# A change to a kernel

A Trainium2 kernel in raw Bass. Each change is traced through the code before it is run; then its result is given, and at the end why.

## The inputs

From the reference program:

~~~python
D_MODEL = 1024
BATCH = 1
SEQ = 256
DEPTH = 1
HEAD_DIM = 64
DIL_GROUPS = ((128, 1), (512, 4), (2048, 16))
A_HEADS_PER_GROUP = 4
A_HEADS = A_HEADS_PER_GROUP * len(DIL_GROUPS)
A_OUT = A_HEADS_PER_GROUP * HEAD_DIM
B_HEADS = 4
B_V_DIM = 2 * HEAD_DIM
B_OUT = B_HEADS * B_V_DIM
C_HEADS = 4
C_OUT = C_HEADS * HEAD_DIM
IDX_HEADS = 8
IDX_DIM = 64
TOPK_MAX = 256
D_FF = 2816
NUM_BUCKETS = 32
MAX_DISTANCE = 2048
BIAS_HEADS = A_HEADS + B_HEADS + C_HEADS
Q_BLOCK = 128
RMS_EPS = 1e-6
A_QKV_COLS = 3 * A_HEADS * HEAD_DIM
B_QK_COLS = 4 * B_HEADS * HEAD_DIM
B_V_COLS = B_HEADS * B_V_DIM
C_COLS = C_HEADS * HEAD_DIM + 2 * HEAD_DIM
IDX_COLS = IDX_HEADS * IDX_DIM + IDX_DIM + IDX_HEADS
GATE_COLS = 3 * D_MODEL
N_IN = A_QKV_COLS + B_QK_COLS + B_V_COLS + C_COLS + IDX_COLS + GATE_COLS
CTX_LEN = 256
GRID_W = 64
HY_WIDTH = 512
HY_BANDS = 16
HY_EMB = 2 * HY_BANDS + 1
HY_FILTER_ORDER = 64
HY_DECAY_TARGET = 1e-2
HY_DECAY_SHORT = 0.3
HY_DECAY_LONG = 1.5
def setup_inputs(seed=0):
    out = dict(first_inputs(seed))
    for name, value in second_inputs(seed + 1).items():
        if name != "x":
            out[name + "_2"] = value
    return out
def setup_inputs(seed=0):
    import zlib
    import numpy as np
    out = dict(_drawn_inputs(seed))
    spreads = {}
    factors = {'diff_lambda': 3.464,
     'hy_conv_b_2': 3.187,
     'hy_ffn_b1_2': 4.201,
     'hy_ffn_b2_2': 2.736,
     'hy_freq_2': 7.518,
     'rw_ln_b_2': 7.163}
    for name, (base, spread) in spreads.items():
        noise = np.random.default_rng([zlib.crc32(name.encode()), seed]).standard_normal(out[name].shape)
        drawn = base * np.exp(spread * noise) if base else spread * noise
        out[name] = jnp.asarray(drawn.astype(out[name].dtype))
    for name, factor in factors.items():
        out[name] = (out[name] * factor).astype(out[name].dtype)
    return out
~~~

## The kernel

This version passes the check below. Parts that the changes do not touch are left out, as marked.

~~~python
import math
from contextlib import ExitStack
import concourse.bass as bass
import numpy as np
from concourse import mybir
P = 128
T = 256
TT = T // P
D = 1024
KC = D // P
D_FF = 2816
FC = D_FF // P
# ... lines 13 to 15 left out
A_HEADS, B_HEADS, C_HEADS, IDX_HEADS = 12, 4, 4, 8
# ... lines 17 to 33 left out
F32R = mybir.dt.float32r
AX_X = mybir.AxisListType.X
AX_XY = mybir.AxisListType.XY
# ... lines 37 to 42 stand in the diff
    def mark(self, name):
        self.first[name] = len(self.src)
    def add(self, n, src):
# ... lines 46 to 51 left out
    def rows(self, name, w):
        self.mark(name)
        chunks = w.rearrange("(k p) n -> p k n", p=P)
        for i in range(chunks.shape[1] // 2):
            self.add(WT, chunks[:, 2 * i:2 * i + 2, :])
# ... lines 57 to 62 left out
ROW_A = {n: sum(VEC_A_ROWS[:i]) for i, n in enumerate(VEC_A)}
ROW_B = {n: sum(VEC_B_ROWS[:i]) for i, n in enumerate(VEC_B)}
# ... lines 65 to 68 left out
        self.nc, self.ctx, self.phase, self.made = nc, ctx, phase, {}
# ... lines 70 to 78 left out
class Chain:
    def __init__(self, eng, sem):
        self.eng, self.sem, self.n = eng, sem, 0
    def __call__(self, ins):
        self.n += 1
        ins.then_inc(self.sem, 1)
        self.eng.wait_ge(self.sem, self.n)
# ... lines 86 to 88 left out
    def sync(self):
        self.eng.wait_ge(self.sem, self.n)
class G:
    pass
def load_tiles(g, sp, upto):
    st = g.stream
    while g.issued < min(upto, len(st.src)):
        i = g.issued
        if i >= R:
            sp.wait_ge(g.tiles_split, i - R + 1)
        n, src = st.src[i]
        dst = g.ring[:, i % R, 0:n]
        if len(src.shape) == 3:
            dst = dst.rearrange("p (k n) -> p k n", k=src.shape[1])
        sp.dma_start(dst, src).then_inc(g.tile_loaded[i % R], 16)
        g.issued += 1
def wait_tile(g, eng, i):
    eng.wait_ge(g.tile_loaded[i % R], 16 * (i // R + 1))
# ... lines 107 to 125 stand in the diff
    pe.wait_ge(g.tiles_split, s + 1)
    return [w[:, s % H, 0:n].rearrange("p (k n) -> p k n", k=k) for w in (g.whi, g.wlo)]
def wait_used(g, eng, i):
    eng.wait_ge(g.split_used, i + 1)
def with_splits(split, tiles, after):
    for k, i in enumerate(tiles):
        split(i)
        if k >= 2:
            after(k - 2)
    for k in range(max(0, len(tiles) - 2), len(tiles)):
        after(k)
# ... lines 137 to 140 left out
def rms_transposed(g, nc, S, src, dst, gain, shift):
    xn, ss, ps = g.xn, g.ss, g.ps
    def act(eng):
        for t in range(TT):
            nc.scalar.activation(xn[:, t], src[:, t], ACT.Square, accum_out=ss[:, t:t + 1]).then_inc(S["squares"], 1)
        eng.wait_ge(S["mean"], 1)
        nc.scalar.activation(ss[:, 4:6], ss[:, 2:4], ACT.Sqrt).then_inc(S["root"], 1)
    def dve(eng, ch):
        eng.wait_ge(S["squares"], TT)
        nc.vector.tensor_scalar(ss[:, 2:4], ss[:, 0:2], 1.0 / D, EPS, ALU.mult, ALU.add).then_inc(S["mean"], 1)
        eng.wait_ge(S["root"], 1)
# ... lines 152 to 154 left out
        for q in range(4):
            t, half = q // 2, q % 2
            eng.wait_ge(S["turned"], q + 1)
            pq = ps[:, q % 2, :].rearrange("p (k n) -> p k n", k=4)
            where = (slice(None), slice(4 * half, 4 * half + 4), slice(P * t, P * t + P))
# ... lines 160 to 165 left out
            eng.wait_ge(S["xt"], q + 1)
    def pe(eng):
        for q in range(4):
            t, half = q // 2, q % 2
            if half == 0:
                eng.wait_ge(S["normed"], t + 1)
            if q >= 2:
                eng.wait_ge(S["xt"], q - 1)
# ... lines 174 to 177 left out
        eng.wait_ge(S["xt"], 4)
# ... lines 179 to 226 left out
class Entry:
    order = [(0, 0), (1, 0), (0, 1), (1, 1)]
    def __init__(self, nc, g, S, src, gain, pair, first):
        self.nc, self.g, self.S, self.src, self.gain, self.pair, self.first = nc, g, S, src, gain, pair, first
# ... lines 231 to 243 left out
    def act(self, act):
        nc, g, S = self.nc, self.g, self.S
        split_hi(nc, g, act, self.first)
        for q in range(4):
            act.wait_ge(S["turned"], q + 1)
            for k in range(4):
                ps, gain, hi, lo = self.quarter(q, k)
# ... lines 251 to 257 left out
    def dve(self, dve):
        nc, g, S = self.nc, self.g, self.S
        split_lo(nc, g, dve, self.first)
        for q in range(4):
            dve.wait_ge(S["xt_hi"], q + 1)
            for k in range(4):
                ps, gain, hi, lo = self.quarter(q, k)
# ... lines 265 to 271 left out
def setup_phase(nc, g, I):
    with ExitStack() as ctx:
# ... lines 274 to 281 left out
        block = ctx.enter_context(nc.Block(no_gpsimd_drain=True))
# ... lines 283 to 295 left out
        def _(act):
            put_rows(act, VEC_A, VEC_A_ROWS, ROW_A, 0)
            for j, n in enumerate(("hy_freq_2", "hy_ffn_b1_2", "hy_ffn_b2_2")):
                act.dma_start(rows[HY64_ROW + j:HY64_ROW + j + 1, 0, 0:HD], I[n]).then_inc(S["rows"], 16)
                act.dma_start(rows[HY64_ROW + j:HY64_ROW + j + 1, 0, HD:P], I[n]).then_inc(S["rows"], 16)
            act.dma_start(wide[0:8], I["mod_b_2"][0:1, 3 * D:5 * D].rearrange("l (r n) -> (l r) n", n=T)).then_inc(S["rows"], 16)
            act.dma_start(wide[8:12], I["norm2_pre_2"].rearrange("l (r n) -> (l r) n", n=T)).then_inc(S["rows"], 16)
            act.dma_start(buckets[:, 0:BIAS_HEADS], I["rel_bias"]).then_inc(S["buckets"], 16)
            act.dma_start(buckets[:, BIAS_HEADS:], I["k_onehot"]).then_inc(S["buckets"], 16)
            act.dma_start(dmask[:], I["k_dmask"]).then_inc(S["buckets"], 16)
            act.dma_start(lamv[:, 0:256], I["diff_lambda"].rearrange("l a b -> l (a b)").to_broadcast([P, 256])
                          ).then_inc(S["lam"], 16)
            act.wait_ge(S["lamsum"], 1)
            nc.scalar.activation(lamv[:, 258:260], lamv[:, 256:258], ACT.Exp).then_inc(S["lamexp"], 1)
        @block.sync
        def _(sp):
            sp.dma_start(g.ident[:], I["k_ident"]).then_inc(S["ident"], 16)
            put_rows(sp, VEC_B, VEC_B_ROWS, ROW_B, 1)
            sp.dma_start(g.x[:], I["x"].rearrange("b (t p) d -> p (b t) d", p=P)).then_inc(S["x"], 16)
            load_tiles(g, sp, 2)
            load_tiles(g, sp, R)
            sp.dma_start(g.causal[:], I["k_causal"]).then_inc(g.bias_stored, 16)
            sp.wait_ge(S["x"], 16)
            sp.wait_ge(S["dbias"], 1)
            sp.dma_start(g.bias_dram, dbias[:]).then_inc(g.bias_stored, 16)
        @block.tensor
        def _(pe):
            pe.wait_ge(S["ident"], 16)
            pe.wait_ge(S["rows"], n_rows)
            nc.tensor.transpose(g.ps[:, 0, 0:NA], rows[0:NA, 0, :], g.ident[0:NA, 0:NA])
            for h in range(2):
                nc.tensor.transpose(g.ps[:, 3, 12 * h:12 * h + 12], paired(wide[:])[:, 0, h], g.ident[0:12, 0:12])
            nc.tensor.transpose(g.ps[:, 1, 0:NB], rows[0:NB, 1, :], g.ident[0:NB, 0:NB]).then_inc(S["cols"], 1)
            pe.wait_ge(S["buckets"], 48)
            nc.tensor.matmul(g.ps[0:BIAS_HEADS, 2, 0:DIST], buckets[:, 0:BIAS_HEADS], buckets[:, BIAS_HEADS:],
                             start=True, stop=True).then_inc(S["bias_ps"], 1)
        @block.vector
        def _(dve):
            ch = Chain(dve, S["dve"])
            nc.vector.memset(g.ones[:], 1.0)
            dve.wait_ge(S["cols"], 1)
            nc.vector.tensor_copy(g.va[:, 0:NA], g.ps[:, 0, 0:NA])
            nc.vector.tensor_copy(g.vb[:, 0:NB], g.ps[:, 1, 0:NB])
            nc.vector.tensor_copy(g.pairs[:].rearrange("p h r -> p (h r)"), g.ps[:, 3, 0:24])
# ... lines 340 to 347 left out
            ch(nc.vector.tensor_tensor(lamv[:, 260:261], lamv[:, 258:259], lamv[:, 259:260], ALU.subtract))
            ch(nc.vector.tensor_scalar(g.lam[:], lamv[:, 260:261], LAM_INIT, None, ALU.add))
LATE = 8
def ffn_phase(nc, g, name, gain_row, beside=None):
    with ExitStack() as ctx:
        S = Sems(nc, ctx, name)
        side = beside(S, ctx, name) if beside else None
        late = [ctx.enter_context(nc.sbuf_tensor(f"{name}_late_{part}", [P, LATE, T], F32R)) for part in ("hi", "lo")]
# ... lines 356 to 369 stand in the diff
        def hidden(m):
            f = 2 * m
            return [x[:, f:f + 2] for x in early] if f < FC - LATE else [x[:, f - FC + LATE:f - FC + LATE + 2] for x in late]
# ... lines 373 to 375 left out
        def _(sp):
            if side:
                side.start_loads(sp)
                for k in range(2 * pairs):
                    load_tiles(g, sp, first + k + R + 1)
                    side.load(sp, k)
                side.load_context(sp)
            load_tiles(g, sp, down0 + pairs + R)
            if side:
                side.store(sp)
        @block.tensor
        def _(pe):
            entry.pe(pe)
            for k in range(2 * pairs):
                m, u = k // 2, k % 2
                if side:
                    side.pe(pe, k)
                w = split_pair(g, pe, first + k, KC)
# ... lines 394 to 432 left out
        def _(act):
            entry.act(act)
            if side:
                side.act_start(act)
            def gate(k):
                if side:
                    side.act(act, k) if k < 2 * pairs else side.act_down(act, k - 2 * pairs)
                if k >= 2 * pairs or k % 2:
                    return
                m = k // 2
                act.wait_ge(S["scaled"], m + 1)
                nc.scalar.activation(silu[:, m % 2], silu[:, m % 2], ACT.Silu).then_inc(S["silu"], 1)
            with_splits(lambda i: split_hi(nc, g, act, i) if i >= first + 2 else None, tiles, gate)
            if side:
                side.act_end(act)
        @block.gpsimd
        def _(pool):
            if side:
                side.pool_start(pool)
            pool.wait_ge(S["rstd_copied"], 1)
            for m in range(pairs):
                if side and m == 5:
                    side.pool(pool)
                pool.wait_ge(S["silu"], m + 1)
                nc.gpsimd.tensor_tensor(both(silu[:, m % 2]), both(silu[:, m % 2]), per_token(rstd), ALU.mult).then_inc(S["weighed"], 1)
            if side:
                side.normed.pool(pool)
        @block.vector
        def _(dve):
# ... lines 462 to 469 left out
            def evacuate(k):
# ... lines 471 to 477 left out
                wait_used(g, dve, first + k)
# ... lines 479 to 484 left out
                hi, lo = (x.rearrange("p f t -> p (f t)") for x in hidden(m))
                ch(nc.vector.tensor_copy(hi, tmp[:]))
                nc.vector.tensor_tensor(lo, tmp[:], hi.bitcast(F32), ALU.subtract).then_inc(S["hid"], 1)
                dve.wait_ge(S["hid"], m + 1)
            with_splits(lambda i: split_lo(nc, g, dve, i) if i >= first + 2 else None, tiles, evacuate)
            wait_used(g, dve, down0 + pairs - 1)
# ... lines 491 to 494 left out
class Gates:
    def __init__(self, nc, g, S, pr, parts, i0, n):
        self.nc, self.g, self.S, self.pr, self.parts, self.i0, self.n = nc, g, S, pr, parts, i0, n
# ... lines 498 to 504 left out
    def hi(self, act, q):
        ring, (hi, lo) = self.weights(q)
        if q % 4 == 0:
            wait_tile(self.g, act, self.i0 + q // 4)
        if q >= 2:
            act.wait_ge(*self.sem_of("gate_used", self.g.split_used, q - 2))
        self.nc.scalar.copy(hi, ring).then_inc(self.sem_of("gate_hi", self.g.hi_done, q)[0], 1)
    def lo(self, pool, q):
        ring, (hi, lo) = self.weights(q)
        pool.wait_ge(*self.sem_of("gate_hi", self.g.hi_done, q))
        self.nc.gpsimd.tensor_tensor(lo, ring, hi.bitcast(F32), ALU.subtract
                                     ).then_inc(self.sem_of("gate_lo", self.g.tiles_split, q)[0], 1)
    def pe(self, pe, q):
        pe.wait_ge(*self.sem_of("gate_lo", self.g.tiles_split, q))
# ... lines 519 to 528 left out
    def copy_out(self, act, m):
        i = self.i0 + m
        wait_used(self.g, act, i)
        n = self.g.stream.src[i][0] // KC
        c0 = N_IN - 256 * (self.n - m) + (256 - self.g.stream.src[self.i0 + self.n - 1][0] // KC)
# ... lines 534 to 543 left out
def mixer_phase(nc, g):
    with ExitStack() as ctx:
        S = Sems(nc, ctx, "mix")
        def sb(name, shape):
            return ctx.enter_context(nc.sbuf_tensor(name, shape, F32))
        pr = sb("proj", [P, TT, N_IN])
        ps = g.ps
        in0 = g.stream.first["w_in"]
        n_all = g.stream.first["w_branch_a"] - in0
# ... lines 553 to 559 stand in the diff
            @block.sync
            def _(sp):
                load_tiles(g, sp, in0 + n_in + R)
            @block.tensor
            def _(pe):
                entry.pe(pe)
                for k in range(n_in):
                    if k >= 4:
                        pe.wait_ge(S1["copied"], k - 3)
                    column_product(nc, g, pe, in0 + k, ps[:, k % 4, :], entry if k == 0 else None)
            def copy_out(k):
# ... lines 571 to 574 left out
            def _(act):
                entry.act(act)
                act.wait_ge(S1["rstd"], 1)
                def copy(k):
                    wait_used(g, act, in0 + k)
                    dst, src = copy_out(k)
                    for t in range(TT):
                        ins = nc.scalar.activation(dst[:, t], src[:, t], ACT.Copy, scale=g.ss[:, 6 + t:7 + t])
                    ins.then_inc(S1["copied"], 1)
                with_splits(lambda i: split_hi(nc, g, act, i) if i >= in0 + 2 else None, tiles, copy)
            @block.vector
            def _(dve):
                entry.dve(dve)
                for i in tiles[2:]:
                    split_lo(nc, g, dve, i)
        mixer_attention(nc, g, pr, in0 + n_in, n_all - n_in)
        mixer_out(nc, g, pr)
def mixer_attention(nc, g, pr, gate0, n_gates):
    with ExitStack() as ctx:
# ... lines 594 to 599 left out
        parts = [ctx.enter_context(nc.sbuf_tensor(f"gate_{part}", [P, 2, WT // 4], F32R)) for part in ("whi", "wlo")]
        gates = Gates(nc, g, S, pr, parts, gate0, n_gates)
        with ExitStack() as inner:
# ... lines 603 to 605 left out
            block = inner.enter_context(nc.Block(no_gpsimd_drain=True))
# ... lines 607 to 610 left out
            def _(sp):
                skew = bass.AP(tensor=g.bias_dram.tensor, offset=0, ap=[[1, P], [DIST, BIAS_HEADS], [1, T]])
                sp.wait_ge(g.bias_stored, 32)
                sp.dma_start(g.bias[:], skew).then_inc(S1["skewed"], 16)
                sp.dma_start(flip[:], g.I["k_flip"]).then_inc(S1["skewed"], 16)
                load_tiles(g, sp, gate0 + 2 + R)
# ... lines 617 to 656 left out
            def _(pool):
                gates.lo(pool, 0)
                gates.lo(pool, 1)
                pool.wait_ge(S1["inverse"], 1)
                for n in (1, 3, 5):
                    nc.gpsimd.tensor_tensor(*scaled(n), ALU.mult).then_inc(S1["unit1"], 1)
                    if n == 1:
                        gates.lo(pool, 2)
                        gates.lo(pool, 3)
                for w in range(4, 10):
                    gates.lo(pool, w)
# ... lines 668 to 734 left out
def index_scores(nc, g, pr, qt, score, gates):
    with ExitStack() as ctx:
# ... lines 737 to 742 left out
        block = ctx.enter_context(nc.Block(no_gpsimd_drain=True))
        pairs = [(t, m) for t in range(TT) for m in range(IDX_HEADS // 2)]
        @block.sync
        def _(sp):
            load_tiles(g, sp, gates.i0 + 3 + R)
        @block.gpsimd
        def _(pool):
            for w in range(10, 14):
                gates.lo(pool, w)
        @block.tensor
        def _(pe):
            for i, (t, m) in enumerate(pairs):
                nk = causal_keys(t)[0]
                if i >= 2:
                    pe.wait_ge(S["relu"], i - 1)
                for u in range(2):
                    lo = HD * u
                    mm = nc.tensor.matmul(ps[:, 2 * (i % 2) + u, 0:nk], qt[lo:lo + HD, QI + m, P * t:P * t + P],
                                          qt[lo:lo + HD, QI + 4, 0:nk], start=True, stop=True)
                mm.then_inc(S["raw"], 1)
                if i in (1, 2, 5, 7):
                    gates.pe(pe, {1: 8, 2: 9, 5: 10, 7: 11}[i])
        @block.scalar
        def _(act):
            gates.copy_out(act, 1)
            for i, (t, m) in enumerate(pairs):
                nk = causal_keys(t)[0]
                if i in (3, 4, 7):
                    gates.hi(act, {3: 10, 4: 11, 7: 12}[i])
                act.wait_ge(S["raw"], i + 1)
                if i >= 2:
                    act.wait_ge(S["added"], 2 * (i - 1))
                b = 2 * (i % 2)
                nc.scalar.activation(relu[:, i % 2, :, 0:nk], ps[:, b:b + 2, 0:nk], ACT.Relu, scale=HD ** -0.5).then_inc(S["relu"], 1)
            gates.hi(act, 13)
# ... lines 778 to 816 left out
def softmax_units(nc, g, pr, qt, score, keep, gates):
    with ExitStack() as ctx:
# ... lines 819 to 830 left out
        block = ctx.enter_context(nc.Block(no_gpsimd_drain=True))
# ... lines 832 to 853 left out
        def _(sp):
            load_tiles(g, sp, gates.i0 + gates.n + R)
        @block.gpsimd
        def _(pool):
            for w in range(14, 4 * gates.n):
                gates.lo(pool, w)
        @block.tensor
        def _(pe):
            def scores(p):
# ... lines 863 to 865 left out
                for j in range(n):
                    for i in (2 * p, 2 * p + 1):
                        u, h, t = steps[i]
                        nk = causal_keys(t)[0]
                        cq, ck, lo = heads_of(u, h, j)
# ... lines 871 to 886 left out
            def outputs(i):
# ... lines 888 to 891 left out
                for j in range(n_turn[u]):
                    for kt in range(t + 1):
# ... lines 894 to 898 left out
                        first = n == 0 if joint else kt == 0
# ... lines 900 to 944 left out
        def _(dve):
# ... lines 946 to 978 left out
            def weights(i):
# ... lines 980 to 993 left out
                v.scalar_tensor_tensor(l0, l0, rden[:, i % 4, 0:1], l1, ALU.mult, ALU.subtract).then_inc(S["probs"], 1)
# ... lines 995 to 1070 left out
def turned_lo(nc, g, dve, S, pair, dst_name, n, bank0=0):
    for q in range(TT * n // 4):
        dve.wait_ge(S[dst_name + "_hi"], q + 1)
        lo, src = turned_place(g, pair[1], q, n, bank0)
        hi = turned_place(g, pair[0], q, n, bank0)[0]
        nc.vector.tensor_tensor(lo, src, hi.bitcast(F32), ALU.subtract).then_inc(S[dst_name], 1)
def mixer_out(nc, g, pr):
    with ExitStack() as ctx:
        S = Sems(nc, ctx, "mo")
# ... lines 1080 to 1086 stand in the diff
        br0 = g.stream.first["w_branch_a"]
        out0 = g.stream.first["w_out"]
        a, c, b0, b1 = range(br0, br0 + 4)
        block = ctx.enter_context(nc.Block(no_gpsimd_drain=True))
# ... lines 1091 to 1103 left out
        def _(sp):
            load_tiles(g, sp, out0 + 4 + R)
        @block.scalar
        def _(act):
# ... lines 1108 to 1121 left out
            split_hi(nc, g, act, a)
# ... lines 1123 to 1128 left out
            split_hi(nc, g, act, c)
# ... lines 1130 to 1145 left out
        def _(pool):
            for t in range(TT):
                pool.wait_ge(S["gated"], 3 + t)
                nc.gpsimd.tensor_tensor(y[:, t], y[:, t], tmp[:, t], ALU.add).then_inc(S["y_ac"], 1)
        @block.vector
        def _(dve):
            ch = Chain(dve, S["dve"])
            v = nc.vector
            def lo_o(q):
                dve.wait_ge(S["ot_hi"], q + 1)
                dst, from_ = turned_o(1, q)
                hi = turned_o(0, q)[0].bitcast(F32)
                if q >= 2:
                    v.scalar_tensor_tensor(dst, from_, dnorm, hi, ALU.mult, ALU.subtract).then_inc(S["ot"], 1)
                else:
                    v.tensor_tensor(dst, from_, hi, ALU.subtract).then_inc(S["ot"], 1)
# ... lines 1162 to 1168 left out
            def lo_y(q):
                dve.wait_ge(S["yt_hi"], q + 1)
                dst, from_ = turned_y(1, q)
                v.tensor_tensor(dst, from_, turned_y(0, q)[0].bitcast(F32), ALU.subtract).then_inc(S["yt"], 1)
# ... lines 1173 to 1261 left out
def token_product(nc, g, pe, lhs, i0, n_tiles, k0=0):
    for m in range(n_tiles):
        w = split_pair(g, pe, i0 + m, 2)
# ... lines 1265 to 1271 left out
def tile_product(nc, g, pe, lhs, i, t, k, first, last):
    w = split_pair(g, pe, i, 2)
    for c in range(2):
        for n in range(2):
            mm = product3(nc, g.ps[:, 4 + 2 * t + n, :], [x[:, k + c, P * t:P * t + P] for x in lhs],
                          [x[:, c, 512 * n:512 * n + 512] for x in w], first and c == 0, last and c == 1)
    return mm
def allocate(nc, ctx, g):
# ... lines 1280 to 1283 left out
    g.ring = sb("ring", [P, R, WT])
    g.ident, g.va, g.vb = sb("ident", [P, P]), sb("va", [P, NA]), sb("vb", [P, NB])
    g.ones, g.pairs = sb("ones", [P, T]), sb("pairs", [P, 2, 12])
    g.lam, g.ss = sb("lam", [P, 1]), sb("ss", [P, 8])
    g.x, g.xquarter = sb("x", [P, TT, D]), sb("xquarter", [P, 4, P])
    g.scale, g.shift = sb("scale", [P, 3, KC]), sb("shift", [P, 3, KC])
    g.tile_loaded = [ctx.enter_context(nc.semaphore(f"tile_loaded_{i}")) for i in range(R)]
# ... lines 1291 to 1296 stand in the diff
    def ffn(name):
        gate, up = I[f"{name}_w_gate"][0], I[f"{name}_w_up"][0]
        st.mark(name)
        for c in range(0, D_FF, 256):
            for w in (gate, up):
                st.add(WT, w[:, c:c + 256].rearrange("(k p) n -> p k n", p=P))
# ... lines 1303 to 1309 left out
def first_block(nc, g, I, ctx, dump=None):
# ... lines 1311 to 1344 left out
CH = 32
# ... lines 1346 to 1369 left out
class Modulation:
# ... lines 1371 to 1375 left out
        self.nc, self.g, self.I, self.S, self.ps = nc, g, I, S, g.ps
# ... lines 1377 to 1398 left out
        I, S = self.I, self.S
# ... lines 1400 to 1441 left out
    def pe(self, pe, k):
# ... lines 1443 to 1481 left out
        if self.SPEC <= k < self.SPEC + 4:
            j = k - self.SPEC
            pe.wait_ge(S["spectrum"], j + 1)
            for t in range(TT):
                side = self.fsum if j < 2 else self.fdiff
# ... lines 1487 to 1549 left out
    def act(self, act, k):
# ... lines 1551 to 1560 left out
        if self.TAPS <= k < self.TAPS + 4:
# ... lines 1562 to 1564 left out
            nc.scalar.activation(self.decay[:, t, HY_W * n:HY_W * n + HY_W], self.side(j), ACT.Abs).then_inc(S["abs"], 1)
    def side(self, j):
# ... lines 1567 to 1580 left out
    def dve(self, dve, ch, k):
# ... lines 1582 to 1595 left out
        if self.TAPS <= k < self.TAPS + 4:
# ... lines 1597 to 1601 left out
            v.tensor_tensor(self.side(j), ps[:, 7, :], self.decay[:, t, HY_W * n:HY_W * n + HY_W], ALU.mult).then_inc(S["tap"], 1)
# ... lines 1603 to 1637 left out
def feature_product(g, nc, pe, S, i0, n_chunks, x, banks=4, after={}):
# ... lines 1639 to 1653 left out
def wait_feature(g, eng, S, i0, n, last):
    if n % 2 or n == last:
        wait_used(g, eng, i0 + n // 2)
    else:
        eng.wait_ge(S["even_chunk"], n // 2 + 1)
# ... lines 1659 to 1670 left out
    def __init__(self, nc, g, I, S, sb, keys, banks, squares=None):
        self.nc, self.g, self.I, self.S, self.keys, self.banks = nc, g, I, S, keys, banks
# ... lines 1673 to 1713 left out
def context_phase(nc, g, I, z):
    with ExitStack() as ctx:
        S = Sems(nc, ctx, "ctx")
        def sb(name, shape):
            return ctx.enter_context(nc.sbuf_tensor(name, shape, F32))
# ... lines 1719 to 1725 stand in the diff
        @block.sync
        def _(sp):
            units.load(sp)
            load_tiles(g, sp, i0 + 5)
            load_lora(g, sp, I, 0)
            load_tiles(g, sp, i0 + 5 + R)
        @block.tensor
        def _(pe):
            feature_product(g, nc, pe, S, i0, 9, g.xt2, after={7: units.pe_sums, 8: units.pe_back})
        @block.gpsimd
        def _(pool):
            normed.pool(pool)
            pool.wait_ge(S["keys_mixed"], PAIRS)
            units.pool(pool)
        @block.scalar
        def _(act):
# ... lines 1742 to 1744 left out
            def copy_out(k):
                for n in range(2 * k, min(2 * k + 2, 9)):
                    wait_feature(g, act, S, i0, n, 8)
# ... lines 1748 to 1752 left out
                if k == 2:
                    act.wait_ge(S["keys_mixed"], PAIRS)
# ... lines 1755 to 1761 stand in the diff
            act.wait_ge(S["consts"], 96)
        @block.vector
        def _(dve):
            ch = Chain(dve, S["dve"])
            def mix(k):
# ... lines 1767 to 1779 left out
                if k == 3:
                    units.dve_sums(dve)
# ... lines 1782 to 1788 stand in the diff
        S = Sems(nc, ctx, "proj2")
        def sb(name, shape):
            return ctx.enter_context(nc.sbuf_tensor("pj_" + name, shape, F32))
        raw = sb("raw", [P, 4, T])
# ... lines 1793 to 1799 stand in the diff
        tiles = range(i0, i0 + nf // 2)
        features = IN2_ORDER
        block = ctx.enter_context(nc.Block(no_gpsimd_drain=True))
        @block.sync
        def _(sp):
            for dst, src in ((fz[:], I["k_fz"].rearrange("(t p) n -> p t n", p=P)), (gi[:], I["k_gi"].rearrange("(k p) n -> p k n", p=P)),
                             (alt[:], I["k_alt"])):
                sp.dma_start(dst, src).then_inc(S["consts"], 16)
            units.load(sp)
            load_lora(g, sp, I, 0)
            load_tiles(g, sp, i0 + nf // 2 + R)
        @block.tensor
        def _(pe):
# ... lines 1813 to 1844 left out
            feature_product(g, nc, pe, S, i0, nf, g.xt2, banks,
                            after={11: turn, 13: spectrum, 18: key_sums, 21: lambda pe: back(pe, 0), 24: last})
        @block.gpsimd
        def _(pool):
            pool.wait_ge(S["mixed"], 8)
            nc.gpsimd.tensor_tensor(zh[:, 4:8], zh[:, 4:8], zh[:, 8:12], ALU.mult).then_inc(S["z"], 1)
            pool.wait_ge(S["mixed"], 16)
            units.pool(pool)
        @block.scalar
        def _(act):
            def copy_out(k):
                for n in (2 * k, 2 * k + 1):
                    wait_feature(g, act, S, i0, n, nf - 1)
# ... lines 1858 to 1866 left out
                    act.wait_ge(S["zspec"], 1)
                    units.act_squares(act)
                if k == 10:
# ... lines 1870 to 1876 stand in the diff
            v = nc.vector
            def mix(n):
                dve.wait_ge(S["fcopied"], n + 1)
# ... lines 1880 to 1888 left out
            def multiply(h):
                cols = slice(T * h, T * h + T)
                re, im = (ps[:, 4 + 2 * h + i, :].rearrange("p (k n) -> p k n", k=2) for i in range(2))
                ch.add(v.tensor_tensor(ys[:, 0:2, cols], re, hs[:, 0:2, cols], ALU.mult))
                ch.add(v.tensor_tensor(ys[:, 2:4, cols], re, hs[:, 2:4, cols], ALU.mult))
                ch.add(v.tensor_tensor(cross[:, 0:2], im, hs[:, 2:4, cols], ALU.mult))
                ch.add(v.tensor_tensor(cross[:, 2:4], im, hs[:, 0:2, cols], ALU.mult))
                ch.sync()
                ch(v.tensor_tensor(ys[:, 0:2, cols], ys[:, 0:2, cols], cross[:, 0:2], ALU.subtract))
                v.tensor_tensor(ys[:, 2:4, cols], ys[:, 2:4, cols], cross[:, 2:4], ALU.add).then_inc(S["ys"], 1)
# ... lines 1899 to 1905 left out
            def after(k):
                mix(2 * k)
# ... lines 1908 to 1910 left out
                mix(2 * k + 1)
# ... lines 1912 to 1918 left out
                    units.dve_sums(dve)
                if k == 10:
                    units.dve_inverse(dve)
# ... lines 1922 to 1928 stand in the diff
    part = {"tm": sb("tm", [P, NCH, PAIRS, HD]), "rm": sb("rm", [P, NCH, PAIRS, HD])}
    if not ctx_only:
        part |= {"g1": sb("g1", [P, PAIRS, T]), "g2": sb("g2", [P, TT, RW_HEADS, P])}
# ... lines 1932 to 1942 left out
def recurrence_inputs(nc, g, I, z, ar, bk, tok, pc, store, part, st, ctx_only, name, d):
    with ExitStack() as ctx:
# ... lines 1945 to 1953 left out
        before = States(nc, g, S, store, part, st, ctx_only, 0) if d else None
# ... lines 1955 to 1957 left out
        block = ctx.enter_context(nc.Block(no_gpsimd_drain=True))
# ... lines 1959 to 1962 left out
        first, last = (CH - 1, 0) if d else (0, CH - 1)
        later, sooner = (slice(0, CH - 1), slice(1, CH)) if d else (slice(1, CH), slice(0, CH - 1))
        if d == 0:
            @block.sync
            def _(sp):
                sp.wait_ge(S["lora"], 1)
                load_lora(g, sp, I, 1)
# ... lines 1970 to 2016 left out
        def _(pool):
            p_ = nc.gpsimd
            for c in range(PAIRS):
                pool.wait_ge(S["rate"], c + 1)
                p_.tensor_scalar(keys[:, c], av[:, c], col(g, "rw_k_a_2", c), g.ika[:, c:c + 1], ALU.mult, ALU.add
                                 ).then_inc(S["keyed"], 1)
            pool.wait_ge(S["bk"], 1)
            pool.wait_ge(S["exp"], 3)
            p_.tensor_tensor(chunked(ebk[:, 0]), chunked(bk[:, :, 0, :]), pc[:].unsqueeze(3).to_broadcast([P, PAIRS, NCH, CH]),
                             ALU.mult).then_inc(S["ready"], 1)
            if not ctx_only:
                pool.wait_ge(S["keys"], 1)
                if d == 0:
                    ins = p_.tensor_copy(store["kmod"], keys[:])
                else:
                    ins = p_.tensor_tensor(store["kmod"], store["kmod"], keys[:], ALU.add)
                ins.then_inc(S["keys_kept"], 1)
# ... lines 2034 to 2081 left out
def recurrence_chunks(nc, g, ar, bk, tok, pc, store, part, ctx_only, name, d):
    with ExitStack() as ctx:
# ... lines 2084 to 2101 left out
        block = ctx.enter_context(nc.Block(no_gpsimd_drain=True))
# ... lines 2103 to 2137 left out
        def spread_places(q, r):
            first, k0, n = {1: (0, 0, 8), 2: (P, 0, 8), 3: (P, 1, 4)}[r]
# ... lines 2140 to 2142 left out
        def _(pe):
# ... lines 2144 to 2148 left out
            for q, r in order():
# ... lines 2150 to 2224 left out
                else:
# ... lines 2226 to 2231 left out
                    for k in range(2):
                        for c in ((0, 2), (1, 3))[(r + 1) % 2]:
                            for e in range(2):
                                hs, rows, out = 2 * e + k, group(c), by_chunk(q)[HD * e:HD * e + HD, c]
                                cols = head_columns(h4, hs)
# ... lines 2237 to 2363 left out
class States:
    def __init__(self, nc, g, S, store, part, st, ctx_only, d):
        self.nc, self.g, self.S, self.store, self.part, self.st, self.ctx_only, self.d = nc, g, S, store, part, st, ctx_only, d
# ... lines 2367 to 2369 left out
    def pe_step(self, pe, n):
        nc, S, st, ps, part = self.nc, self.S, self.st, self.g.ps, self.part
        k = self.chunk(n)
        pe.wait_ge(S["state"], n + 1)
        if n < self.moves:
            for pr in range(PAIRS):
                for par in range(2):
                    lo = HD * par
                    o0 = 256 * (n % 2) + pr * HD
                    mm = nc.tensor.matmul(ps[lo:lo + HD, 6, o0:o0 + HD], part["tm"][lo:lo + HD, k, pr],
                                          st[lo:lo + HD, n, pr], start=True, stop=True)
# ... lines 2381 to 2389 left out
        for pr in range(PAIRS):
            for par in range(2):
                lo = HD * par
                mm = nc.tensor.matmul(ps[CH * c:CH * c + CH, par, 256 * t + HD * pr:256 * t + HD * pr + HD],
                                      part["g1"][lo:lo + HD, pr, CH * k:CH * k + CH], st[lo:lo + HD, n, pr],
# ... lines 2395 to 2419 left out
def recurrence_states(nc, g, store, part, st, name, d):
    with ExitStack() as ctx:
# ... lines 2422 to 2427 stand in the diff
            for n in range(NCH):
                states.pe_step(pe, n)
                if n < 4:
# ... lines 2431 to 2438 stand in the diff
            for n in range(states.moves):
                states.dve_step(dve, n)
                if 1 <= n < 5:
                    normed.dve_lo(dve, n - 1)
                if n < 4:
                    normed.dve_scale(dve, n)
GATES_PACE = 2
ROOT_TILE = 6
def merge_phase(nc, g, I, z, yh, store, part, state):
    with ExitStack() as ctx:
        S = Sems(nc, ctx, "mg")
# ... lines 2450 to 2455 left out
        q, post = halves[:, 0].rearrange("p (c n) -> p c n", c=PAIRS), halves[:, 1]
        lng, lnb, gup = (part["g2"].rearrange("p t h n -> p (t h n)")[:, RW_WIDTH * i:RW_WIDTH * i + RW_WIDTH] for i in range(3))
# ... lines 2458 to 2464 stand in the diff
        y, vt = store["y"], store["v"]
        ps, v = g.ps, nc.vector
        i0, hy0, rw0, out0 = (g.stream.first[n] for n in ("w_gates", "hy_proj", "rw_proj", "w_out_2"))
        block = ctx.enter_context(nc.Block(no_gpsimd_drain=True))
# ... lines 2469 to 2473 left out
        def _(sp):
            load_tiles(g, sp, i0 + R + (NCH - 1) // GATES_PACE + 1)
            sp.wait_ge(S["y"], 1)
            for dst, src in ((lng[:], I["rw_ln_g_2"].to_broadcast([P, RW_WIDTH])), (lnb[:], I["rw_ln_b_2"].to_broadcast([P, RW_WIDTH])),
                             (gup[:], I["rw_g_up_2"][0]), (hsel[:], I["k_headsel"]), (post[:], g.post_dram[0:1, 0].to_broadcast([P, D]))):
                sp.dma_start(dst, src).then_inc(S["consts"], 16)
            load_tiles(g, sp, out0 + 4)
            freed = {s: max(i for i in range(out0, out0 + R) if i % R in (s, s + 1)) for s in (0, 2)}
            for s in sorted(freed, key=freed.get):
                sp.wait_ge(g.tiles_split, freed[s] + 1)
                load_expert_pair(nc, g, sp, I, s)
# ... lines 2485 to 2489 left out
        def wait_sum(eng, t, last, n):
            if t:
                wait_used(g, eng, last)
            else:
                eng.wait_ge(S["first_tile"], n)
# ... lines 2495 to 2549 left out
        def _(act):
            def gate(i):
                wait_used(g, act, i0 + i)
# ... lines 2553 to 2570 left out
            def hi(q):
# ... lines 2572 to 2587 left out
        def _(dve):
# ... lines 2589 to 2621 left out
            v.tensor_tensor(g.xt2[1][:, 0:4], yh[:], g.xt2[0][:, 0:4].bitcast(F32), ALU.subtract).then_inc(S["yh"], 1)
# ... lines 2623 to 2635 left out
            for t in range(TT):
                dve.wait_ge(S["yt_hi"], t + 1)
                lo, src = branch_rows(1, t)
                v.tensor_tensor(lo, src, branch_rows(0, t)[0].bitcast(F32), ALU.subtract).then_inc(S["yt"], 1)
            def mix(t):
# ... lines 2641 to 2643 left out
            def lo(q):
                dve.wait_ge(S["mt_hi"], q + 1)
                dst, from_ = turned_mixed(1, q)
                v.tensor_tensor(dst, from_, turned_mixed(0, q)[0].bitcast(F32), ALU.subtract).then_inc(S["mt"], 1)
# ... lines 2648 to 2684 left out
def router_phase(nc, g, I, xet, mt, aff):
    with ExitStack() as ctx:
# ... lines 2687 to 2694 left out
        xn_lo, xn_hi = (ctx.enter_context(nc.sbuf_tensor(f"rt_xn_{part}", [P, TT, D], F32R)) for part in ("lo", "hi"))
# ... lines 2696 to 2699 left out
        block = ctx.enter_context(nc.Block(no_gpsimd_drain=True))
        @block.sync
        def _(sp):
            sp.dma_start(rw[:].rearrange("p (j h) e -> p j (h e)", h=2), I["router_w_2"][0].rearrange("(j p h) e -> p j (h e)", p=P, h=2)
                         ).then_inc(S["consts"], 16)
            sp.dma_start(iota[:], I["k_iota"]).then_inc(S["consts"], 16)
            for n in range(R, EX_LATE, 2):
                load_expert_pair(nc, g, sp, I, n)
# ... lines 2708 to 2744 left out
        def _(act):
            act.wait_ge(S["turned"], 1)
            for k in range(4, 8):
                ins = nc.scalar.activation(xt[:, k], ps[:, k // 2, T * (k % 2):T * (k % 2) + T], ACT.Identity,
                                           scale=gain[:, k:k + 1], bias=shift[:, k:k + 1])
                if k > 5:
                    ins.then_inc(S["xt_late"], 1)
            act.wait_ge(S["max"], 1)
            for t in range(TT):
                nc.scalar.activation(aff[:, t], ps[:, 4, NE * t:NE * t + NE], ACT.Exp, bias=st[:, t, 1:2],
                                     accum_out=st[:, t, 2:3]).then_inc(S["exp"], 1)
            for t in range(TT):
                nc.scalar.copy(xn_hi[:, t], g.xn[:, t]).then_inc(S["xn_hi"], 1)
        @block.gpsimd
        def _(pool):
            nc.gpsimd.memset(zero, 0.0).then_inc(S["zeroed"], 1)
            pool.wait_ge(S["logits"], 1)
            for t in range(TT):
                pool.wait_ge(S["xn_hi"], t + 1)
                nc.gpsimd.tensor_tensor(xn_lo[:, t], g.xn[:, t], xn_hi[:, t].bitcast(F32), ALU.subtract).then_inc(S["xn_lo"], 1)
# ... lines 2765 to 2796 left out
def expert_phase(nc, g, I, xet, mt, aff, out_dram):
    with ExitStack() as ctx:
# ... lines 2799 to 2810 left out
        block = ctx.enter_context(nc.Block(no_gpsimd_drain=True))
        def loaded(eng, n):
            if n % 2 == 0:
                eng.wait_ge(g.ex_loaded[n % ER], 16 * (n // ER + 1))
            elif n == NE * TPE - 1:
                eng.wait_ge(S["last_tile"], 16)
        @block.sync
        def _(sp):
            last = NE * TPE - 2
            for n in range(EX_LATE, last + 2, 2):
                if n >= ER:
                    sp.wait_ge(used, n - ER + 2)
                if n == last:
                    rows = I["exp_w2_2"][0].rearrange("e (k p h) n -> p (e k) (h n)", h=4, p=P)[:, 4 * NE - 1, :]
                    sp.dma_start(expert_slots(g, n % ER, 1), rows[:, 0:WT]).then_inc(g.ex_loaded[n % ER], 16)
                    sp.dma_start(expert_slots(g, n % ER + 1, 1), rows[:, WT:2 * WT]).then_inc(S["last_tile"], 16)
# ... lines 2827 to 2830 left out
            for t in range(TT):
                for h in range(2):
                    cols = slice(512 * h, 512 * h + 512)
                    sp.wait_ge(S["done"], 2 * t + h + 1)
                    sp.dma_start(out_dram[P * t:P * t + P, cols], g.x[:, t, cols]).then_inc(S["out"], 16)
            sp.wait_ge(S["out"], 32 * TT)
        @block.tensor
        def _(pe):
            mm_ = nc.tensor.matmul
            def expert(e):
# ... lines 2841 to 2856 left out
                for c in range(4):
                    cols = hid[:].rearrange("s (p h) -> s h p", h=4)[:, c, :]
# ... lines 2859 to 2904 left out
        def _(dve):
# ... lines 2906 to 2934 left out
            def added(t):
                ch.sync()
                for h in range(2):
                    cols = slice(512 * h, 512 * h + 512)
                    v.tensor_tensor(g.x[:, t, cols], g.x[:, t, cols], tmp[:, t, cols], ALU.add).then_inc(S["done"], 1)
# ... lines 2940 to 2945 left out
def second_block(nc, g, I, out_dram, dump=None):
# ... lines 2947 to 3042 left out
    g.I = I
    g.stream = Stream()
# ... lines 3045 to 3057 left out
    arrays, I = {}, {}
# ... lines 3059 to 3061 left out
        I[name] = nc.dram_tensor(f"in_{name}", a.shape, mybir.dt.from_np(a.dtype), kind="ExternalInput").ap()
    for name, a in (constants() | constants_2()).items():
        arrays[name] = a
        I[name] = nc.dram_tensor(name, a.shape, mybir.dt.from_np(a.dtype), kind="ExternalInput").ap()
# ... lines 3066 to 3069 left out
~~~

## The check

Each version is built for the chip and then run in the instruction-level simulator with its race detector on. The run must end, and the outputs must be finite and agree with the reference within bounds. A version can fail by a data race, a semaphore race, a deadlock, NaN or inf, wrong values, a read of memory that it has not written, or a refusal by the build. The simulator fills memory that was never written with NaN and refuses most reads of bytes that still belong to an earlier tile.

## Change 1, to the kernel above

~~~diff
--- before.py
+++ after.py
@@ -37,6 +37,8 @@
 WT = 2048
 R = 4
 H = 3
+SPLIT_BASE = 229344 - 8 * 3 * 2048
+AHEAD = 2
 class Stream:
     def __init__(self):
         self.src, self.first = [], {}
@@ -107,19 +109,21 @@
 def tile3(g, i, k):
     n = g.stream.src[i][0]
     return g.ring[:, i % R, 0:n].rearrange("p (k n) -> p k n", k=k)
-def split_buffers(nc, ctx, g, name):
-    g.whi = ctx.enter_context(nc.sbuf_tensor(f"{name}_whi", [P, H, WT], F32R))
-    g.wlo = ctx.enter_context(nc.sbuf_tensor(f"{name}_wlo", [P, H, WT], F32R))
+def split_buffers(nc, g):
+    g.whi, g.wlo = (nc.alloc_sbuf_tensor_at(f"split_{part}", [P, H, WT], F32R, offset=SPLIT_BASE + 4 * H * WT * k)
+                    for k, part in enumerate(("hi", "lo")))
+def below_splits(nc):
+    assert nc.sbuf_base <= SPLIT_BASE
 def split_hi(nc, g, act, i):
     s, n = i, g.stream.src[i][0]
     wait_tile(g, act, i)
     if s >= H:
         act.wait_ge(g.split_used, s - H + 1)
     nc.scalar.copy(g.whi[:, s % H, 0:n], g.ring[:, i % R, 0:n]).then_inc(g.hi_done, 1)
-def split_lo(nc, g, dve, i):
+def split_lo(nc, g, eng, i):
     s, n = i, g.stream.src[i][0]
-    dve.wait_ge(g.hi_done, s + 1)
-    nc.vector.tensor_tensor(g.wlo[:, s % H, 0:n], g.ring[:, i % R, 0:n], g.whi[:, s % H, 0:n].bitcast(F32),
+    eng.wait_ge(g.hi_done, s + 1)
+    eng.tensor_tensor(g.wlo[:, s % H, 0:n], g.ring[:, i % R, 0:n], g.whi[:, s % H, 0:n].bitcast(F32),
                             ALU.subtract).then_inc(g.tiles_split, 1)
 def split_pair(g, pe, i, k):
     s, n = i, g.stream.src[i][0]
@@ -356,14 +360,14 @@
         early = [ctx.enter_context(nc.sbuf_tensor(f"{name}_hid_{part}", [P, FC - LATE, T], F32R)) for part in ("hi", "lo")]
         silu = ctx.enter_context(nc.sbuf_tensor(f"{name}_silu", [P, 2, 2 * T], F32))
         tmp = ctx.enter_context(nc.sbuf_tensor(f"{name}_tmp", [P, 2 * T], F32))
-        split_buffers(nc, ctx, g, name)
+        below_splits(nc)
         xt, ps = g.xt2, g.ps
         first = g.stream.first[name]
         down0 = g.stream.first[name + "_down"]
         entry = Entry(nc, g, S, g.x, g.va[:, gain_row:gain_row + KC], xt, first)
         diag, rstd = g.xquarter[:, 0:2], g.xquarter[:, 2:4].rearrange("p a n -> p (a n)")
         pairs = FC // 2
-        tiles = list(range(first, down0 + pairs))
+        tiles = list(range(first, down0 + pairs + (AHEAD if side else 0)))
         block = ctx.enter_context(nc.Block(no_gpsimd_drain=True))
         def both(x):
             return x.rearrange("p (f t) -> p f t", f=2)
@@ -553,7 +557,7 @@
         n_in = -(-GATE_COL // 256)
         with ExitStack() as inner:
             S1 = Sems(nc, inner, "mixin")
-            split_buffers(nc, inner, g, "mixin")
+            below_splits(nc)
             entry = Entry(nc, g, S1, g.x, g.va[:, ROW_A["mix_norm"]:ROW_A["mix_norm"] + KC], g.xt2, in0)
             tiles = list(range(in0, in0 + n_in))
             block = inner.enter_context(nc.Block(no_gpsimd_drain=True))
@@ -1080,7 +1084,7 @@
         def sb(name, shape):
             return ctx.enter_context(nc.sbuf_tensor(name, shape, F32))
         ps, o = g.ps, g.o
-        split_buffers(nc, ctx, g, "mixout")
+        below_splits(nc)
         y, tmp, sq = pr[:, :, 0:D], pr[:, :, D:2 * D], pr[:, :, 2 * D:2 * D + 512]
         st = sb("st", [P, TT, 8])
         dnorm = col(g, "diff_out_norm")
@@ -1291,6 +1295,7 @@
     g.hi_done, g.tiles_split, g.split_used = (
         ctx.enter_context(nc.semaphore(n)) for n in ("hi_done", "tiles_split", "split_used"))
     g.issued = 0
+    split_buffers(nc, g)
     g.turned = ctx.enter_context(ExitStack())
     g.xt2 = [g.turned.enter_context(nc.sbuf_tensor(f"xt_{part}", [P, KC, T], F32R)) for part in ("hi", "lo")]
 def first_stream(st, I):
@@ -1719,7 +1724,7 @@
         raw, table = sb("ctx_raw", [P, 9, T]), sb("ctx_table", [P, 1])
         normed = Normed(nc, g, S, g.x, g.xn, 0)
         units = UnitKeys(nc, g, I, S, sb, z[:, 4:8], (5, 6))
-        split_buffers(nc, ctx, g, "ctx")
+        below_splits(nc)
         i0 = g.stream.first["w_state"]
         tiles = range(i0, i0 + 5)
         block = ctx.enter_context(nc.Block(no_gpsimd_drain=True))
@@ -1755,7 +1760,7 @@
                     units.act_squares(act)
                 if k == 3:
                     units.act_root(act)
-            with_splits(lambda i: split_hi(nc, g, act, i), tiles, copy_out)
+            with_splits(lambda i: split_hi(nc, g, act, i) if i >= i0 + AHEAD else None, tiles, copy_out)
             nc.scalar.activation(table[:], g.ones[:, 0:1], ACT.Tanh)
             act.wait_ge(S["lora_mixed"], 1)
             nc.scalar.activation(z[0:64, 12, :], z[0:64, 12, :], ACT.Tanh)
@@ -1782,7 +1787,7 @@
                     units.dve_inverse(dve)
                 if k == 4:
                     units.dve_units(dve)
-            with_splits(lambda i: split_lo(nc, g, dve, i), tiles, mix)
+            with_splits(lambda i: split_lo(nc, g, dve, i) if i >= i0 + AHEAD else None, tiles, mix)
             dve.wait_ge(S["normed"], TT)
 def project_phase(nc, g, I, z, zh, yh):
     with ExitStack() as ctx:
@@ -1793,7 +1798,7 @@
         fz, gi, alt = sb("fz", [P, TT, 2 * T + 1]), sb("gi", [P, 4, T]), sb("alt", [1, T])
         zt, ys, ny, cross = sb("zt", [P, TT, HY_W]), sb("ys", [P, 4, HY_W]), sb("ny", [1, HY_W]), sb("cross", [P, 4, T])
         units = UnitKeys(nc, g, I, S, sb, z[:, 4:8], (3, 6), zt[:].rearrange("p t n -> p (t n)").rearrange("p (c n) -> p c n", c=PAIRS))
-        split_buffers(nc, ctx, g, "proj")
+        below_splits(nc)
         ps, hs = g.ps, g.hs
         i0 = g.stream.first["w_in_2"]
         nf, banks = HYC + RWC, 3
@@ -1870,7 +1875,7 @@
                     units.act_root(act)
                     act.wait_ge(S["mixed"], features.index(HYC + 12) + 1)
                     nc.scalar.activation(z[0:64, 12, :], z[0:64, 12, :], ACT.Tanh)
-            with_splits(lambda i: split_hi(nc, g, act, i), tiles, copy_out)
+            with_splits(lambda i: split_hi(nc, g, act, i) if i >= i0 + AHEAD else None, tiles, copy_out)
         @block.vector
         def _(dve):
             ch = Chain(dve, S["dve"])
@@ -1922,7 +1927,7 @@
                 if k == 11:
                     dve.wait_ge(S["ny"], 1)
                     gate(0)
-            with_splits(lambda i: split_lo(nc, g, dve, i), tiles, after)
+            with_splits(lambda i: split_lo(nc, g, dve, i) if i >= i0 + AHEAD else None, tiles, after)
 def recurrence_parts(nc, ctx, ctx_only, name):
     def sb(n, shape):
         return ctx.enter_context(nc.sbuf_tensor(f"{name}_{n}", shape, F32))
@@ -2422,6 +2427,9 @@
         S = Sems(nc, ctx, name + "s")
         states = States(nc, g, S, store, part, st, True, d)
         normed = Normed(nc, g, S, g.x, g.xn, 0)
+        i0 = g.stream.first["w_in_2"]
+        ahead = range(i0, i0 + AHEAD)
+        below_splits(nc)
         block = ctx.enter_context(nc.Block(no_gpsimd_drain=True))
         @block.tensor
         def _(pe):
@@ -2431,8 +2439,14 @@
                     normed.pe(pe, n)
         @block.scalar
         def _(act):
+            for i in ahead:
+                split_hi(nc, g, act, i)
             for q in range(4):
                 normed.act_hi(act, q)
+        @block.gpsimd
+        def _(pool):
+            for i in ahead:
+                split_lo(nc, g, pool, i)
         @block.vector
         def _(dve):
             states.dve_start()
@@ -2458,7 +2472,7 @@
         st = sb("st", [P, TT, 4, RW_HEADS])
         cen = part["g1"].rearrange("p c n -> p (c n)").rearrange("p (t f) -> p t f", t=TT)
         sq = z[:, 4:8, :].rearrange("p c n -> p (c n)").rearrange("p (t f) -> p t f", t=TT)
-        split_buffers(nc, ctx, g, "merge")
+        below_splits(nc)
         mixed, tmp = (part[n].rearrange("p n c e -> p (n c e)").rearrange("p (t f) -> p t f", t=TT) for n in ("tm", "rm"))
         ss = sb("ss", [P, 8])
         states = States(nc, g, S, store, part, state, False, 1)
~~~

### Trace

1. The hunks in order.
- Constants `SPLIT_BASE = 229344 - 8 * 3 * 2048` and `AHEAD = 2`.
- `split_buffers` places `whi`/`wlo` at fixed offsets; `below_splits` asserts on `nc.sbuf_base`; `split_lo` takes any engine.
- `ffn_phase`: fixed buffers, and `tiles` grows by 2 when there is a `side`.
- `mixer_phase`, `mixer_out`, `context_phase`, `project_phase`, `merge_phase`: `below_splits(nc)` replaces the allocation.
- `allocate`: one call of `split_buffers`.
- `context_phase` and `project_phase`: ACT and DVE skip the first two splits.
- `recurrence_states`: ACT splits two tiles of `w_in_2` (`hi_done`), and a new Pool body does their low parts (`tiles_split`).

2. Bytes. One buffer is 3 × 2048 × 4 = 24576 bytes, so two are 49152. SPLIT_BASE = 229344 − 49152 = 180192. `whi` covers 180192 to 204768 and `wlo` 204768 to 229344. The Trainium skill's SBUF page gives 224 KiB, 229376 bytes, active per partition, so the end is 32 bytes inside. That page also mentions a 16 KiB descriptor scratch, whose place is not given; the printed lines do not show the builder's limit. The phase totals cannot be formed. Where small tensors follow the assert (`st` of 64 bytes in `mixer_out`, `ss` of 32 in `merge_phase`), the old code also placed them in addition to 49152 bytes. Nothing wrong is shown.

3. Are the contents preserved between phases? The ffn's two ahead tiles go to slots `s % 3` and must survive until `context_phase`; those from `recurrence_states` must survive until `project_phase`. Each of these four phases asserts its base. The call order sits in the left-out part of `second_block`; no printed allocation comes between.

4. The ffn extension. `pairs` = 11, so indices run 0 to 34 instead of 0 to 32. Tiles at indices 33 and 34 are `down0 + 11` and `down0 + 12`. Does the ring hold them? `load_tiles(g, sp, down0 + pairs + R)` issues through `down0 + 14`, each waiting for `tiles_split >= i - 3`. They are loaded.
For index 33, `split_hi` waits `split_used >= s - 2`, meaning the tile at index 30 is used. For 34 it is index 31. The PE's down product uses those without needing the ahead tiles. The pattern is the one of every earlier index: split k, then `after(k - 2)`. No cycle appears.

5. `gate(33)` and `gate(34)` call `side.act_down(act, 11)` and `(act, 12)`, whose body is left out. `gate` then returns because `k >= 2 * pairs`. `evacuate` reaches `wait_used(g, dve, first + k)`; would index 33 wait for a use that comes only in the next phase? Indices 22 to 32 already passed through `evacuate`, and for these `hidden(m)` with m = 11 to 16 would lie beyond the 22 chunks, so the left-out lines 471 to 477 must turn them away first. That closes the visible part; what `side` does with 11 and 12 is not shown.

6. `context_phase`: DVE and ACT skip `i0` and `i0 + 1`. The semaphores were raised in the ffn by ACT (`hi_done`) and DVE (`tiles_split`), so DVE alone still supplies the latter and its increments stay in order. The third split, `i0 + 2`, waits for `tile_loaded` and `split_used >= i0`. This needs `down0 + 11` to be `first["w_state"]`; the stream order is left out.

7. `recurrence_states`, ACT. With j = `first["w_in_2"]`, context's `load_tiles(g, sp, i0 + 5 + R)` loads j to j + 3 if w_state has its five tiles directly before. `split_hi(j)` waits `split_used >= j - 2`, which context met. Ring to `whi` is an ordinary ScalarE copy.

8. Pool operand check. `eng.tensor_tensor` subtracts F32 SBUF operands into an F32R SBUF tensor; `Gates.lo` already performs that operation on GpSimd. No PSUM is involved. Each instruction waits for its `hi_done`.

9. Who waits for Pool here? In the new body Pool raises `tiles_split` from j to j + 1 and then j + 2. PE and DVE of `recurrence_states` print no wait on it, and no instruction follows on Pool. The block is `nc.Block(no_gpsimd_drain=True)`, so its end asks for no Pool drain. The Trainium skill's PSUM page says a sequencer's own signal after an engine instruction shows dispatch, not completion, unless a drain is used. The GPSIMD page adds that completion gates only what waits on the instruction's semaphore. `context_phase` ends with `dve.wait_ge(S["normed"], TT)`, an explicit wait for Pool's `normed` work, in keeping with that.

10. Now `project_phase`. `with_splits` on DVE: k = 0 and 1 give None; k = 2 calls `split_lo` for j + 2 before `after(0)`. It waits `hi_done >= j + 3`. ACT's `split_hi(j + 2)` waits only for `tile_loaded` and `split_used >= j`, met by context's last tile. Thus neither depends on Pool's two increments. DVE then also raises `tiles_split`.
PE's `split_pair` for j waits `tiles_split >= j + 1`. That value can come from Pool's first increment or from DVE's increment for j + 2. If DVE's comes first, PE may read `wlo[:, j % 3]` while Pool is still writing it. For j + 3 the chain closes, since ACT waits `split_used >= j + 1`, after PE has used j. Only the j + 2 increment is loose.

11. Is there an older parallel that would order it? Gate low parts 8 and 9 cross from `mixer_attention` to `index_scores`, but Pool remains the incrementing engine there, and PE waits through `gates.pe`. In the ffn-to-context handover DVE is the engine on both sides. The Pool-to-DVE handover in `recurrence_states` is the only change of incrementer that no printed wait covers.

12. In time Pool probably finishes early: two 2048-element operations beside the state steps. A detector that goes by ordering would still see two unordered incrementers on one wait. The `wlo` data race is the same gap met through that semaphore.

13. Weighing: the addresses, ring loads and slot reuse close. The open places are `side`'s unseen bodies and the undrained Pool. The second has printed lines for it: `no_gpsimd_drain=True`, a new Pool producer nobody in `recurrence_states` waits for, and DVE raising the same semaphore next. The forecast is a semaphore race on `tiles_split` at PE's first wait in `project_phase`. It would pass if the end-of-block barrier holds Pool's completion after all.

Verdict before the run: it fails with a semaphore race (chance of passing: 45 in 100).

### Result

The version failed with a semaphore race.

~~~text
SemaphoreRace: DVE (I-12370) increments semaphore 106:tiles_split from 112 to 113 and is not ordered after PE (I-11517)'s wait for it >= 111, which can be met by Pool (I-11401) (incremented it to 111) and also by this update: on hardware the wait may pass after either.
~~~

## Trying a fix

Step 10 found it. Pool's I-11401 raises `tiles_split` to 111, PE's `split_pair` for tile 110 waits for it, and DVE's I-12370 (112 to 113) is the `split_lo` of tile 112, `i0 + AHEAD`. DVE must first wait for both Pool increments, count 112, before its first split.

~~~diff
--- before.py
+++ after.py
@@ -1928,4 +1928,5 @@
                     dve.wait_ge(S["ny"], 1)
                     gate(0)
+            dve.wait_ge(g.tiles_split, i0 + AHEAD)
             with_splits(lambda i: split_lo(nc, g, dve, i) if i >= i0 + AHEAD else None, tiles, after)
 def recurrence_parts(nc, ctx, ctx_only, name):
~~~

DVE's increments now follow both of Pool's, hence those counted by the waits of PE and SP for 111 and 112, which closes the race and the `wlo` read behind it. Pool's splits wait only for ACT's `hi_done`, so no cycle appears, and no count or space total changes. The handover from the ffn to `context_phase` keeps DVE on both sides. What remains is a later fault in left-out lines, which the first message may have hidden. Chance of passing: 86 in 100.

The patched version passed the check.

The pass confirms that DVE's wait for 112 removes the reported race and that no second fault the check detects was hidden; the patched version was not run on a chip. It cures the fault and keeps Pool's early splits, giving up only the overlap of DVE's first split here with them. "DVE must first wait for both" is too strong: order after the waits of PE and SP for 111 and 112 would also do.

## Why change 1 failed

An increment that a wait did not count is safe when it is ordered after that wait, or after the increments that the wait counted. The checker's message applies this rule. Before the change, `split_lo(nc, g, dve, i), tiles` left these increments of `tiles_split` to DVE alone, whose queue a skill page calls strict FIFO, so they came in tile order.

On a chip, PE could read `g.wlo` while Pool still writes it. The GPSIMD page says completion gates only what waits on the semaphore. Whether the block's end also holds Pool is not printed, and no run shows it.

The trace in hindsight. Step 10 decided it, and its count of increments agrees with the message. One claim in it goes too far. That the chain closes for the fourth tile holds only for PE's wait for the first tile: `s - H + 1` gives `split_used` of at least j + 1, which follows PE's use of tile j. No printed line of the failing version puts that increment after PE's wait for j + 2, which Pool's second increment serves, so "Only the j + 2 increment is loose" is too strong. The wait in the patched version covers both, since it follows both of Pool's increments.

The result settles the doubt in steps 9 and 13 as far as the checker goes: whatever the block's end does, it did not satisfy it. The build accepted the addresses of step 2. Steps 3, 5 and 6 rested on left-out lines, step 11's "only change of incrementer" partly so, and step 12 guessed at timing.

To carry over. When part of a run of increments on one counting semaphore moves to another engine, check at each change of engine that the next engine's first increment is ordered after the earlier engine's increments, or after every wait, of every consumer, that those increments serve.
